# A change to a kernel

A Trainium2 kernel in Tile. Each change is traced through the code before it is run; then its result is given, and at the end why.

## The inputs

From the reference program:

~~~python
D_MODEL = 1024
BATCH = 1
SEQ = 512
DEPTH = 2
N_MIXERS = 2
N_ATTN_LAYERS = (DEPTH + 1) // 2
N_SSM_LAYERS = DEPTH // 2
HEAD_DIM = 64
ATTN_HEADS = D_MODEL // HEAD_DIM
ATTN_GROUPS = ((128, 1), (512, 4), (2048, 16))
N_ATTN_GROUPS = len(ATTN_GROUPS)
ATTN_WIDTH = ATTN_HEADS * HEAD_DIM
QKV_WIDTH = N_ATTN_GROUPS * 3 * ATTN_WIDTH
ALIBI_MAX_BIAS = 8.0
NEG_INF = -1e30
SSM_WIDTH = D_MODEL
SSM_GROUP_CH = 16
SSM_GROUPS = SSM_WIDTH // SSM_GROUP_CH
SSM_STATE = 64
SSM_DIRS = 2
SSM_DT_MIN = 1e-3
SSM_DT_MAX = 1e-1
FFN_HIDDEN = -(-8 * D_MODEL // (3 * 256)) * 256
NORM_EPS = 1e-6
kernel_name = "hybrid_dilated_attn_s5_encoder"
_drawn_inputs = setup_inputs
def setup_inputs(seed: int = 0) -> dict:
    key = jax.random.key(seed)
    ks = jax.random.split(key, 22)
    f32 = jnp.float32
    na, ns = N_ATTN_LAYERS, N_SSM_LAYERS
    g, p, c = SSM_GROUPS, SSM_STATE, SSM_GROUP_CH
    resid = (2 * DEPTH) ** -0.5
    def normal(k, shape, scale):
        return jax.random.normal(k, shape, f32) * scale
    def gain(k, shape):
        return 1.0 + 0.05 * jax.random.normal(k, shape, f32)
    return {
        "x": normal(ks[0], (BATCH, SEQ, D_MODEL), 1.0),
        "attn_norm": gain(ks[1], (na, D_MODEL)),
        "w_qkv": normal(ks[2], (na, D_MODEL, QKV_WIDTH), D_MODEL ** -0.5),
        "w_attn_out": normal(ks[3], (na, ATTN_WIDTH, D_MODEL), ATTN_WIDTH ** -0.5 * resid),
        "ssm_norm": gain(ks[4], (ns, D_MODEL)),
        "w_ssm_in": normal(ks[5], (ns, D_MODEL, SSM_WIDTH), D_MODEL ** -0.5),
        "a_re": -0.5 + 0.05 * jax.random.uniform(ks[6], (ns, SSM_DIRS, g, p), f32, -1.0, 1.0),
        "a_im": math.pi * jnp.arange(p, dtype=f32) + 0.05 * normal(ks[7], (ns, SSM_DIRS, g, p), 1.0),
        "log_dt": jax.random.uniform(ks[8], (ns, SSM_DIRS, g), f32,
                                     math.log(SSM_DT_MIN), math.log(SSM_DT_MAX)),
        "b_re": normal(ks[9], (ns, SSM_DIRS, g, p, c), (2 * c) ** -0.5),
        "b_im": normal(ks[10], (ns, SSM_DIRS, g, p, c), (2 * c) ** -0.5),
        "c_re": normal(ks[11], (ns, SSM_DIRS, g, c, p), p ** -0.5),
        "c_im": normal(ks[12], (ns, SSM_DIRS, g, c, p), p ** -0.5),
        "d_skip": normal(ks[13], (ns, SSM_WIDTH), 1.0),
        "w_glu": normal(ks[14], (ns, SSM_WIDTH, 2 * D_MODEL), SSM_WIDTH ** -0.5 * resid),
        "ffn_norm": gain(ks[15], (DEPTH, D_MODEL)),
        "w_ffn_in": normal(ks[16], (DEPTH, D_MODEL, 2 * FFN_HIDDEN), D_MODEL ** -0.5),
        "w_ffn_out": normal(ks[17], (DEPTH, FFN_HIDDEN, D_MODEL), FFN_HIDDEN ** -0.5 * resid),
        "final_norm": gain(ks[18], (D_MODEL,)),
    }
def setup_inputs(seed=0):
    import zlib
    import numpy as np
    out = dict(_drawn_inputs(seed))
    spreads = {}
    factors = {'attn_norm': 5.09,
     'ssm_norm': 32.164,
     'a_re': 200.0,
     'a_im': 2.877,
     'log_dt': 2.951,
     'b_re': 12.016,
     'b_im': 12.035,
     'c_re': 11.878,
     'c_im': 11.79,
     'ffn_norm': 4.906}
    for name, (base, spread) in spreads.items():
        noise = np.random.default_rng([zlib.crc32(name.encode()), seed]).standard_normal(out[name].shape)
        drawn = base * np.exp(spread * noise) if base else spread * noise
        out[name] = __import__('jax').numpy.asarray(drawn.astype(out[name].dtype))
    for name, factor in factors.items():
        out[name] = (out[name] * factor).astype(out[name].dtype)
    return out
~~~

## The kernel

This version passes the check below. Parts that the changes do not touch are left out, as marked.

~~~python
from contextlib import ExitStack
import numpy as np
import concourse.bass as bass
import concourse.tile as tile
from concourse import mybir
F32 = mybir.dt.float32
F32R = mybir.dt.float32r
ACTF = mybir.ActivationFunctionType
ALU = mybir.AluOpType
PSUM = bass.MemoryType.PSUM
P = 128
S = 512
D = 1024
KT = D // P
# ... lines 15 to 21 left out
def consts():
# ... lines 23 to 28 left out
        for T in range(2):
# ... lines 30 to 47 left out
    part = np.arange(128)
# ... lines 49 to 53 left out
def fv(ap):
    return ap.bitcast(F32)
class WStream:
# ... lines 57 to 60 left out
        self.lo_engine = k.nc.vector
# ... lines 62 to 80 left out
    def split_to(self, n):
        nc = self.k.nc
        while self.ns <= min(n, len(self.units) - 1):
            w = self.raw.pop(self.ns)
            a, b = w.shape[1], w.shape[2]
            hi = self.pool.tile([P, 1024], F32R, tag="whi", name="whi")
            lo = self.pool.tile([P, 1024], F32R, tag="wlo", name="wlo")
            hv, lv = (t[:, 0:a * b] for t in (hi, lo))
            wv = w.rearrange("p a b -> p (a b)")
            if self.ns in self.swap:
                src = w.rearrange("p a (g c) -> p a c g", c=16)
                h4, l4 = (t.rearrange("p (a c g) -> p a c g", a=a, c=16) for t in (hv, lv))
                nc.scalar.activation(out=h4, in_=src, func=ACTF.Copy)
                self.lo_engine.tensor_tensor(out=l4, in0=src, in1=fv(h4), op=ALU.subtract)
            else:
                nc.scalar.activation(out=hv, in_=wv, func=ACTF.Copy)
                self.lo_engine.tensor_tensor(out=lv, in0=wv, in1=fv(hv), op=ALU.subtract)
            self.hl[self.ns] = tuple(t.rearrange("p (a b) -> p a b", a=a) for t in (hv, lv))
            self.ns += 1
    def get(self, ahead=None):
        n = self.n
        self.n += 1
        self.load_to(n + self.la)
        self.split_to(n + (self.sa if ahead is None else ahead))
        return self.hl.pop(n)
# ... lines 106 to 130 left out
    def tile(self, shape, dt, tag, name):
        pool, tag = self.pools[self.n % len(self.pools)]
        self.n += 1
        return pool.tile(shape, dt, tag=tag, name=name)
# ... lines 135 to 140 left out
class Tables:
# ... lines 142 to 144 left out
        self.nc, self.a, self.ident, self.pool = k.nc, a, ident, pool
        self.rho, self.spare, self.ext = rho, [], None
# ... lines 147 to 153 left out
        self.z, self.C = {}, {}
# ... lines 155 to 160 left out
    def t(self, n, shape, bufs=1, tag=None):
# ... lines 162 to 170 left out
    def exp(self, x, out, em1=None):
        V = self.V
# ... lines 173 to 175 left out
        t, t2 = self.ext
        sc = [t[:, 128 * i:128 * i + n[0]] for i in range(4)]
        xc, nf, r, p = sc
        V.tensor_scalar(out=xc, in0=x, scalar1=-87.0, scalar2=88.0, op0=ALU.max, op1=ALU.min)
        V.tensor_scalar(out=nf, in0=xc, scalar1=self.LOG2E, scalar2=self.MAGIC, op0=ALU.mult, op1=ALU.add)
        V.tensor_scalar(out=nf, in0=nf, scalar1=self.MAGIC, scalar2=None, op0=ALU.subtract)
        V.scalar_tensor_tensor(out=r, in0=nf, scalar=-0.693359375, in1=xc, op0=ALU.mult, op1=ALU.add)
        V.scalar_tensor_tensor(out=r, in0=nf, scalar=2.12194440e-4, in1=r, op0=ALU.mult, op1=ALU.add)
        f = [1.0, 1.0 / 2, 1.0 / 6, 1.0 / 24, 1.0 / 120, 1.0 / 720, 1.0 / 5040]
        V.tensor_scalar(out=p, in0=r, scalar1=f[6], scalar2=None, op0=ALU.mult)
# ... lines 186 to 188 left out
        V.tensor_scalar(out=ii, in0=nf, scalar1=127.0, scalar2=8388608.0, op0=ALU.add, op1=ALU.mult)
# ... lines 190 to 193 left out
        V.scalar_tensor_tensor(out=out, in0=p, scalar=1.0, in1=p2, op0=ALU.add, op1=ALU.mult)
    def sincos(self, x, s, c, cm1):
        V = self.V
# ... lines 197 to 202 left out
        V.tensor_scalar(out=k_, in0=x, scalar1=1.0 / two_pi, scalar2=self.MAGIC, op0=ALU.mult, op1=ALU.add)
        V.tensor_scalar(out=k_, in0=k_, scalar1=self.MAGIC, scalar2=None, op0=ALU.subtract)
        V.scalar_tensor_tensor(out=r, in0=k_, scalar=-P1, in1=x, op0=ALU.mult, op1=ALU.add)
        V.scalar_tensor_tensor(out=r, in0=k_, scalar=-P2, in1=r, op0=ALU.mult, op1=ALU.add)
        V.scalar_tensor_tensor(out=r, in0=k_, scalar=-P3, in1=r, op0=ALU.mult, op1=ALU.add)
        V.tensor_scalar(out=r, in0=r, scalar1=0.25, scalar2=None, op0=ALU.mult)
        V.tensor_tensor(out=y2, in0=r, in1=r, op=ALU.mult)
        fs = [-1.0 / 6, 1.0 / 120, -1.0 / 5040, 1.0 / 362880]
        fc = [-1.0 / 2, 1.0 / 24, -1.0 / 720, 1.0 / 40320, -1.0 / 3628800]
        V.tensor_scalar(out=p, in0=y2, scalar1=fs[3], scalar2=None, op0=ALU.mult)
        for f in fs[2::-1]:
            V.scalar_tensor_tensor(out=p, in0=p, scalar=f, in1=y2, op0=ALU.add, op1=ALU.mult)
        V.scalar_tensor_tensor(out=s, in0=p, scalar=1.0, in1=r, op0=ALU.add, op1=ALU.mult)
        V.tensor_scalar(out=p, in0=y2, scalar1=fc[4], scalar2=None, op0=ALU.mult)
        for f in fc[3::-1]:
            V.scalar_tensor_tensor(out=p, in0=p, scalar=f, in1=y2, op0=ALU.add, op1=ALU.mult)
        V.tensor_scalar(out=c, in0=p, scalar1=1.0, scalar2=None, op0=ALU.add)
# ... lines 220 to 225 left out
    def loads(self):
        nc, a = self.nc, self.a
        self.ld = self.pool.tile([P, 512], F32, tag="tm2", name="ld")[0:64, 0:256].rearrange("p (i d s) -> p i d s", i=2, d=2)
# ... lines 229 to 241 left out
    def params(self):
        nc = self.nc
        ops = []
        V = self.V = Later(nc.vector, ops)
        ps = self.psb.tile([P, 2, 64], F32, tag="b", name="aps2")
# ... lines 247 to 249 left out
        are, aim, dt = (ps_[:, 64 * i:64 * i + 64] for i in range(3))
# ... lines 251 to 254 left out
        V.tensor_tensor(out=zz[:, 0:64], in0=are, in1=dt, op=ALU.mult)
        V.tensor_scalar(out=zz[:, 64:128], in0=zz[:, 0:64], scalar1=8.0, scalar2=None, op0=ALU.mult)
# ... lines 257 to 260 left out
        V.tensor_tensor(out=th[:, 0:64], in0=aim, in1=dt, op=ALU.mult)
# ... lines 262 to 276 left out
        V.tensor_tensor(out=pw[0][:, 0, :], in0=ez[:, 0:64], in1=cs[:, 0:64], op=ALU.mult)
        V.tensor_tensor(out=pw[1][:, 0, :], in0=ez[:, 0:64], in1=sn[:, 0:64], op=ALU.mult)
        t1 = self.scratch("pt1", 512)
        t1, t2, iv, lm1 = t1[:, 0:256], t1[:, 256:320], t1[:, 320:384], t1[:, 384:448]
        V.tensor_tensor(out=lm1, in0=em[:, 0:64], in1=cs[:, 0:64], op=ALU.mult)
        V.tensor_tensor(out=lm1, in0=lm1, in1=cm[:, 0:64], op=ALU.add)
        V.tensor_tensor(out=iv, in0=are, in1=are, op=ALU.mult)
        V.tensor_tensor(out=t2, in0=aim, in1=aim, op=ALU.mult)
        V.tensor_tensor(out=iv, in0=iv, in1=t2, op=ALU.add)
        V.reciprocal(out=iv, in_=iv)
# ... lines 287 to 315 left out
        self.Z = self.t("Z", [2, 4, 15, 16])
# ... lines 317 to 333 left out
        ps = self.psb.tile([P, 2, 128], F32, tag="b", name="cps")
        for i in range(2):
            nc.tensor.transpose(ps[:, i, :], ct[:, i].rearrange("p d s -> p (d s)"), self.ident)
        self.C[T] = self.t("C", [2, 8, 16], 2)
        nc.scalar.activation(out=self.C[T].rearrange("p i g c -> p i (g c)"), in_=ps, func=ACTF.Copy)
    def elem_ph(self, T, i):
# ... lines 340 to 343 left out
        lo = [self.AB[:, j, :, 0, 8 * T:8 * T + 8].rearrange("p k (g o) -> p g o k", o=1).to_broadcast(sh) for j in range(2)]
        hi = [self.AB[:, j, :, 1, 8 * T:8 * T + 8].rearrange("p k (g o) -> p g k o", o=1).to_broadcast(sh) for j in range(2)]
# ... lines 346 to 356 left out
        nc, V = self.nc, self.nc.vector
# ... lines 358 to 372 left out
    def elem_out(self, T, s):
        tt = self.nc.gpsimd.tensor_tensor
        g0 = 8 * T + 4 * s
        C = self.C[T][:, :, 4 * s:4 * s + 4]
# ... lines 377 to 382 left out
    def elem_z(self, T, s, i):
        nc = self.nc
        B, C = self.B[T, s], self.C[T][:, :, 4 * s:4 * s + 4]
# ... lines 386 to 392 left out
        ps = self.psb.tile([P, 2, 2, 128], F32, tag="b", name="tps")
# ... lines 394 to 399 left out
        ps = self.psb.tile([P, 240], F32, tag="b", name="eps")
# ... lines 401 to 422 left out
    def pieces(self):
# ... lines 424 to 433 left out
        for T in range(KT):
# ... lines 435 to 452 left out
def build(tc, a, out):
# ... lines 454 to 462 left out
    def qk_units(p, lo=0, hi=7):
# ... lines 464 to 484 left out
    for half in range(2):
# ... lines 486 to 494 left out
        for part in range(2):
# ... lines 496 to 505 left out
    LATE = range(4, KT)
# ... lines 507 to 516 left out
    with ExitStack() as ctx:
        left = ctx.enter_context(tc.tile_pool(name="const", bufs=1, side="left"))
        wpool = ctx.enter_context(tc.tile_pool(name="w", bufs=3, side="left"))
        right = ctx.enter_context(tc.tile_pool(name="hT", bufs=1, side="right"))
        ctx.enter_context(tc.manual_schedule())
        ws = WStream(k, units, swap, wpool, 3, 2)
# ... lines 523 to 527 left out
        ident = cst[:, 1032:1160]
# ... lines 529 to 536 left out
        def norm_tile(pool, i, m, src_psum=None):
            src = hT[m] if src_psum is None else src_psum
            hi = pool.tile([P, S], F32R, tag=f"hi{m}", name=f"xhi{m}")
            lo = pool.tile([P, S], F32R, tag=f"lo{m}", name=f"xlo{m}")
# ... lines 541 to 563 left out
        Xp = xs.enter_context(tc.tile_pool(name="X", bufs=1, side="right"))
# ... lines 565 to 568 left out
        at, atp = ExitStack(), ExitStack()
        ap_ = at.enter_context(tc.tile_pool(name="attn", bufs=1, side="left"))
        pss = atp.enter_context(tc.tile_pool(name="pss", bufs=2, space=PSUM))
        pst = atp.enter_context(tc.tile_pool(name="pst", bufs=2, space=PSUM))
# ... lines 573 to 591 left out
        for g, r0 in ((a["ssm_norm"], 0), (a["ffn_norm"], 8)):
# ... lines 593 to 596 left out
        def gain_cols(i):
            n, c0 = (8, 24)[i], (0, 8)[i]
            gp = pst.tile([P, S], F32, tag="pt", name="gtp")[:, 0:n]
# ... lines 600 to 659 left out
        def gemm_a(X, dst, wl=None, ks=range(KT), start=True, stop=True, hook=None):
            hi, lo = wl if wl is not None else ws.get()
            ks = list(ks)
            for kt in ks:
                if hook and kt == hook[0]:
                    hook[1]()
                for j, (w, x) in enumerate(((hi, X[kt][0]), (hi, X[kt][1]), (lo, X[kt][0]))):
                    nc.tensor.matmul(dst, w[:, kt, :], x, start=(start and kt == ks[0] and j == 0),
                                     stop=(stop and kt == ks[-1] and j == 2))
                bg.tick(3 * MM)
# ... lines 670 to 681 left out
                ps = pool.tile([P, S], F32, tag=tag, name="gps")
# ... lines 683 to 745 left out
        def emit_v(blk):
            for g in (1, 2):
                V = ap_.tile([P, 4, 4, 2, 64], F32R, tag=f"VB{g}", name=f"VB{g}")
                ps = [psg.tile([P, 2, 256], F32, tag="g", name="vps") for _ in range(2)]
                wl = [ws.get(), ws.get(ahead=1)]
                for rp in range(2):
                    for half in range(2):
                        hi, lo = wl[half]
# ... lines 754 to 763 left out
                        if rp == 1 and half == 0 and (g == 1 or blk == 0):
                            ws.split_to(ws.n + 1)
                    for r in (2 * rp, 2 * rp + 1):
                        pv = ps[rp][:, r % 2, :].rearrange("p (h e) -> p h e", e=64)
                        nc.scalar.activation(out=V[:, r, :, 0, :], in_=pv, func=ACTF.Copy, scale=rsc[:, r:r + 1])
                        nc.vector.scalar_tensor_tensor(out=V[:, r, :, 1, :], in0=pv, scalar=rsc[:, r:r + 1],
                                                       in1=fv(V[:, r, :, 0, :]), op0=ALU.mult, op1=ALU.subtract)
                if g == 2 and blk:
                    ws.split_to(ws.n + 1)
# ... lines 773 to 784 left out
        def sc1(h, bp):
            c = head(h)
            p, e = h // 2, h % 2
            QA, QB, QL = qk[p]["Q"]
# ... lines 789 to 804 left out
        def sc2(p, rp):
            cc = [head(2 * p + e) for e in range(2)]
            q = qk[p]
            pp = [pss.tile([P, 2, 256], F32, tag="s", name="sps") for e in range(2)]
            for j in range(2):
                r = 2 * rp + j
                cs = slice(r * 128, (r + 1) * 128)
                for i, (nq, nk) in enumerate((("q2", "k2"), ("q3", "k3"))):
                    for e in range(2):
                        rows = slice(64 * e, 64 * e + 64)
                        nc.tensor.matmul(pp[e][:, j, 128 * i:128 * i + 128], q[nq][rows, cs], q[nk][rows, cs],
                                         start=True, stop=True)
            for e, c in enumerate(cc):
                for j in range(2):
                    r = 2 * rp + j
                    nc.vector.tensor_tensor_reduce(out=c.P2[:, r, :], in0=pp[e][:, j, :], in1=dist23,
# ... lines 821 to 830 left out
        def weigh(h, part):
# ... lines 832 to 834 left out
            if part == 0:
# ... lines 836 to 840 left out
            elif part == 1:
                for k_ in range(2):
                    o = slice(4 * k_, 4 * k_ + 4)
                    nc.vector.tensor_tensor(out=w[:, o], in0=st[:, 16 + 4 * (1 - k_):20 + 4 * (1 - k_)], in1=st[:, o], op=ALU.subtract)
                nc.vector.tensor_scalar(out=w, in0=w, scalar1=80.0, scalar2=None, op0=ALU.min)
                nc.scalar.activation(out=w, in_=w, func=ACTF.Exp)
            elif part == 2:
# ... lines 848 to 854 left out
            else:
                for j in range(4):
                    nc.scalar.activation(out=c.P1[:, j, :], in_=c.P1[:, j, :], func=ACTF.Copy, scale=w[:, j:j + 1])
        def tr(h, t):
            c = head(h)
            ps = pst.tile([P, S], F32, tag="pt", name="ptp")
            if t < 2:
                pv = ps.rearrange("p (t r b i) -> p t r b i", t=2, r=4, b=2)
                for u in range(2):
                    m = 2 * t + u
                    bs = ((m, 1), (m + 1, 0)) if m < 3 else ((0, 0), (3, 1))
                    for x, (b, half) in enumerate(bs):
                        nc.tensor.transpose(pv[:, u, :, x, :], c.P1[:, b, half * 128:half * 128 + 128], ident)
            else:
                for u in range(2):
                    r = 2 * (t - 2) + u
                    for g in range(2):
                        nc.tensor.transpose(ps[:, u * 256 + g * 128:u * 256 + g * 128 + 128],
                                            c.P2[:, r, g * 128:g * 128 + 128], ident)
            PT = ap_.tile([P, 2, S], F32R, tag="PT", name="PT", bufs=3)
            nc.scalar.activation(out=PT[:, 0, :], in_=ps, func=ACTF.Copy)
            nc.vector.tensor_tensor(out=PT[:, 1, :], in0=ps, in1=fv(PT[:, 0, :]), op=ALU.subtract)
            c.PT[t] = PT
        def pv(h, t):
# ... lines 879 to 883 left out
            PT = c.PT.pop(t)
# ... lines 885 to 901 left out
            if t == 1:
                t1 = t1x[64 * e:64 * e + 64]
                nc.scalar.activation(out=t1, in_=c.o[64:128, :, 0:256], func=ACTF.Copy)
                nc.vector.tensor_tensor(out=t1, in0=c.o[0:64, :, 256:512], in1=t1, op=ALU.add)
                nc.vector.tensor_tensor(out=oT[p][64 * e:64 * e + 64, :].rearrange("p (b c) -> p b c", b=2),
                                        in0=c.o[0:64, :, 0:256], in1=t1, op=ALU.add)
# ... lines 908 to 912 left out
        def W(h):
            return [(c, lambda i=i: weigh(h, i)) for i, c in enumerate((1500, 1000, 1500, 1200))]
# ... lines 915 to 917 left out
        def mix(x, y):
            n = min(len(x), len(y))
            return [p for q in zip(x, y) for p in q] + x[n:] + y[n:]
        def scores(h):
            w, x = W(h), A(h + 1)
            v = W(h + 1)
            return A(h) + [w[0], x[0], w[1], x[1], w[2], v[0], w[3], v[1]]
        def values(h):
            return mix(B(h), W(h + 1)[2:]) + B(h + 1)
        spans = [[], [], scores(0) + values(0), scores(2) + values(2), scores(4), values(4), scores(6) + values(6),
                 scores(8), values(8), scores(10) + values(10), scores(12), values(12) + A(14)[0::2],
                 A(14)[1::2] + W(14)[:1] + A(15)]
        for st, pieces in zip(plan, spans):
            if st[0] == "qk":
                bg.span(pieces, 24 * MM * (st[3] - st[2]))
                emit_qk(*st[1:])
            else:
                bg.span(pieces, 96 * MM)
# ... lines 936 to 938 left out
        def sq_add(m, acc):
            sq = Yp.tile([P, S], F32, tag="sq", name="sq", bufs=1)
            if m == 0:
                nc.gpsimd.tensor_tensor(out=acc, in0=hT[m], in1=hT[m], op=ALU.mult)
            else:
                nc.gpsimd.tensor_tensor(out=sq, in0=hT[m], in1=hT[m], op=ALU.mult)
                nc.gpsimd.tensor_tensor(out=acc, in0=acc, in1=sq, op=ALU.add)
        def rs_begin(acc, pool, tag):
            ps = pool.tile([P, S], F32, tag=tag, name="msps")
            for r in range(4):
                nc.tensor.matmul(ps[:, r:r + 1], acc[:, r * 128:(r + 1) * 128], ones, start=True, stop=True)
            r_ = left.tile([P, 4], F32, tag="rcol", name="rcol", bufs=2)
            rs_col(ps[:, 0:4], r_)
            return r_
        def rs_end(r_, pool, tag):
            rB = left.tile([P, S], F32, tag="rsB", name="rsB2", bufs=1)
            rs_bcast(pool, tag, r_, rB)
            return rB
        XO = {}
        def xo(m, eng):
            hi = Xp.tile([P, S], F32R, tag=f"hi{m}", name=f"ohi{m}")
            lo = Xp.tile([P, S], F32R, tag=f"lo{m}", name=f"olo{m}")
            nc.scalar.activation(out=hi, in_=oT[m], func=ACTF.Copy)
            eng.tensor_tensor(out=lo, in0=oT[m], in1=fv(hi), op=ALU.subtract)
            XO[m] = (hi, lo)
        w, v = W(14), W(15)
        tailp = [w[1], v[0], w[2], v[1], w[3]] + values(14)
        for m in range(KT - 1):
            xo(m, nc.gpsimd if m else nc.vector)
            if m < 5:
                tailp.pop(0)[1]()
        first = []
        bg.span(tailp, 4 * (KT - 1) * 3 * MM - 3500)
        for m in range(4):
            wl = ws.get(ahead=min(1, 3 - m))
            ps = (psg, psg, pss, pss)[m].tile([P, S], F32, tag="ggss"[m], name="aps")
            if m == 0:
                for i, parts in enumerate((((0, 0), (1, 0)), ((0, 1),))):
                    for kt in range(KT - 1):
                        if (i, kt) == (0, 2):
                            after()
                        for w, x in parts:
                            nc.tensor.matmul(ps, wl[w][:, kt, :], XO[kt][x], start=(i, kt, w) == (0, 0, 0), stop=False)
                        bg.tick((2 - i) * MM)
            else:
                gemm_a(XO, ps, wl=wl, ks=range(KT - 1), stop=False)
            if m + 3 < 4:
                wk = ap_.tile([P, S], F32R, tag="q2", name="wk", bufs=2)[:, 0:256].rearrange("p (l c) -> p l c", l=2)
                for l in range(2):
                    nc.gpsimd.tensor_copy(wk[:, l, :], fv(wl[l][:, KT - 1, :]))
                wl = [wk[:, l:l + 1, :] for l in range(2)]
            first.append((wl, ps))
        bg.span([], 1)
        xo(KT - 1, nc.vector)
        for wl, ps in first:
            for j, (w, x) in enumerate(((0, 0), (0, 1), (1, 0))):
                nc.tensor.matmul(ps, wl[w][:, wl[w].shape[1] - 1, :], XO[KT - 1][x], start=False, stop=(j == 2))
        at.close()
        Yp = ctx.enter_context(tc.tile_pool(name="Y", bufs=1, side="left"))
        f0 = ExitStack()
        acc = Yp.tile([P, S], F32, tag="acc", name="acc", bufs=1)
        tbx = ExitStack()
        tb = tbx.enter_context(tc.tile_pool(name="tab", bufs=1, side="left"))
        dram = ctx.enter_context(tc.tile_pool(name="dram", bufs=1, space=bass.MemoryType.DRAM))
        tabs = Tables(k, a, cst, ident, tb, dram, left.tile([P, 64], F32, name="rho"))
        tabs.loads()
        total = (KT - 5) * 24 * MM - 48 * MM + 2 * (HALF * 2 * 24 + KT * HALF * 3) * MM * 0.925
        Y = []
        for m in range(KT):
            if m == 4:
                atp.close()
                psf = Cycle(((psg, "g"),) * 2 + ((f0.enter_context(tc.tile_pool(name="psf", bufs=2, space=PSUM)), "f"),) * 2)
                psb = f0.enter_context(tc.tile_pool(name="psb", bufs=2, space=PSUM))
                tabs.ptm = f0.enter_context(tc.tile_pool(name="ptm", bufs=1, space=PSUM))
                tabs.pbb = f0.enter_context(tc.tile_pool(name="pbb", bufs=1, space=PSUM))
                tabs.psb = psb
                bg.span(tabs.pieces(), total)
            if m < 4:
                ps = first[m][1]
                ws.split_to(ws.n + min(m, 1))
            else:
                ps = psf.tile([P, S], F32, tag="f", name="aps")
                bg.hold = m == KT - 1
                gemm_a(XO, ps)
                bg.hold = False
            nc.vector.tensor_tensor(out=hT[m], in0=ps, in1=hT[m], op=ALU.add)
            Y.append(norm_tile(Yp, 1, m))
            sq_add(m, acc)
        os_.close()
        xs.close()
        def ffn_in(hp, ep, psp, X, st, lo_, hi_, off, hid, pool_mult):
            def evac(j, gp, up):
                rB = st["rB"]
                g = ep.tile([P, S], F32, tag="g", name="g", bufs=2)
                u = ep.tile([P, S], F32, tag="u", name="u", bufs=2)
                nc.vector.tensor_tensor(out=g, in0=gp, in1=rB, op=ALU.mult)
                nc.scalar.activation(out=g, in_=g, func=ACTF.Silu)
                nc.vector.tensor_tensor(out=u, in0=up, in1=rB, op=ALU.mult)
                eng = nc.gpsimd if pool_mult else nc.vector
                eng.tensor_tensor(out=u, in0=u, in1=g, op=ALU.mult)
                hi = hp.tile([P, S], F32R, tag=f"hh{j - off}", name="hh")
                lo = hp.tile([P, S], F32R, tag=f"hl{j - off}", name="hl")
                nc.scalar.activation(out=hi, in_=u, func=ACTF.Copy)
                nc.vector.tensor_tensor(out=lo, in0=u, in1=fv(hi), op=ALU.subtract)
                hid[j] = (hi, lo)
            late = []
            for j in range(lo_, hi_):
                gp = psp.tile([P, S], F32, tag="f", name="gps2")
                if st["rB"] is None and not late:
                    up = psp.tile([P, S], F32, tag="f", name="ups")
                    both = [(ws.get(ahead=1), gp), (ws.get(ahead=1), up)]
                    bg.hold = True
                    for wl, o in both:
                        gemm_a(X, o, wl=wl, ks=range(KT - 1), stop=False)
                    r_ = rs_begin(*st["acc"])
                    for wl, o in both:
                        gemm_a(X, o, wl=wl, ks=[KT - 1], start=False)
                    bg.hold = False
                    late.append((j, gp, up))
                    continue
                def finish():
                    st["rB"] = rs_end(r_, *st["acc"][1:])
                    evac(*late.pop())
                gemm_a(X, gp, hook=(2, finish) if late else None)
                up = psp.tile([P, S], F32, tag="f", name="ups")
                gemm_a(X, up)
                evac(j, gp, up)
        def silu_state(acc, pool, tag):
            return {"rB": None, "acc": (acc, pool, tag)}
        hp0 = f0.enter_context(tc.tile_pool(name="hid0", bufs=1, side="right"))
        e0 = f0.enter_context(tc.tile_pool(name="e0", bufs=1, side="right"))
        st = silu_state(acc, psb, "b")
        hid = {}
        Z = []
        acc2 = Yp.tile([P, S], F32, tag="acc", name="acc2", bufs=1)
        ld = {}
        tbx2 = []
        def load_tab(T, *names):
            for n in names:
                shape, src = {"Ti": ([8, 2, 128], tabs.TinD[T]), "ph": ([2, S], tabs.PhD[T]), "Bt": ([2, 8, 128], tabs.BD[T]),
                              "Mt": ([8, 128], tabs.MD[T].rearrange("l c g x -> (l c) g x"))}[n]
                t = tbx2[0].tile([P] + shape, F32, tag=n, name=n, bufs=2)
                nc.sync.dma_start(out=t, in_=src)
                ld.setdefault(T, {})[n] = t
        stx = ExitStack()
        for half in range(2):
            ffn_in(hp0, e0, psf, Y, st, half * HALF, (half + 1) * HALF, half * HALF, hid, False)
            for m in range(KT):
                ps = psf.tile([P, S], F32, tag="f", name="fps")
                hs_ = [hid[half * HALF + i] for i in range(HALF)]
                gemm_a(hs_[:8], ps, stop=False)
                gemm_a(hs_[8:], ps, ks=range(HALF - 8), start=False)
                if half == 0:
                    nc.vector.tensor_tensor(out=hT[m], in0=ps, in1=hT[m], op=ALU.add)
                else:
                    t = e0.tile([P, S], F32, tag="g", name="hn", bufs=2)
                    nc.vector.tensor_tensor(out=t, in0=ps, in1=hT[m], op=ALU.add)
                    nc.scalar.activation(out=hT[m].rearrange("p (h r j) -> p r h j", h=2, r=4),
                                         in_=t.rearrange("p (r j h) -> p r h j", h=2, r=4), func=ACTF.Copy)
                    Z.append(norm_tile(Yp, 2, m))
                    sq_add(m, acc2)
                if half == 1 and m == 3:
                    bg.span([], 1)
                    tbx.close()
                    tbx2.append(stx.enter_context(tc.tile_pool(name="stab", bufs=1, side="left")))
                if half == 1 and m >= 3 and m < 7:
                    load_tab((m - 3) // 2, *(("Mt", "Bt"), ("Ti", "ph"))[m % 2])
        f0.close()
# ... lines 1107 to 1114 stand in the diff
        for t in Us:
            nc.vector.memset(t[:, :, 0:1], 0.0)
            nc.vector.memset(t[:, :, 65:66], 0.0)
        rr = [sp.tile([P, 8, 64], F32, name=f"rr{i}") for i in range(2)]
        for t in rr:
            nc.vector.memset(t[:, :, 0:1], 0.0)
        xs_ = {}
        vt = {}
        def s_v(T, g):
            Ti = ld[T]["Ti"]
            U = Us[T % 3]
            if g == 0:
                vt[T] = pV.tile([P, 2, 8, 64], F32, tag="V", name="V")
            V = vt[T]
            us_ = (U[:, g, 0:64], bass.AP(tensor=U.tensor, offset=U.offset + 66 * g + 65, ap=[list(U.ap[0]), [-1, 64]]))
            for ri in range(2):
                for d in range(2):
                    nc.tensor.matmul(V[64 * d:64 * d + 64, ri, g, :], Ti[:, g, ri, 64 * d:64 * d + 64], us_[d],
                                     start=(g == 0), stop=(g == 7))
# ... lines 1134 to 1161 stand in the diff
                xx[T].append(x)
        xx = {}
        def s_R(T):
            R = []
            for i, x in enumerate(xx.pop(T)):
                r = sp.tile([P, 8, 64], F32, tag=f"x{i}", name=f"x{i}", bufs=1)
                nc.scalar.activation(out=r[0:64], in_=x[0:64].rearrange("p (g j) -> p g j", g=8), func=ACTF.Copy)
                b = x[64:128]
                nc.scalar.activation(out=r[64:128], func=ACTF.Copy,
                                     in_=bass.AP(tensor=b.tensor, offset=b.offset + 63, ap=[list(b.ap[0]), [64, 8], [-1, 64]]))
                R.append(r)
            xs_[T] = R
        yps = {}
        ysb = {}
        yT = {}
        def s_out(T, q):
            Bt, Mt = ld[T]["Bt"], ld[T]["Mt"]
            U = Us[T % 3]
            if q == 0:
                yps[T] = pY.tile([P, 4, 8, 16], F32, tag="y", name="yps")
            y = yps[T]
            R = xs_[T]
            for i in range(3):
                for gp in range(2):
                    g = q + 4 * gp
                    o = y[64 * gp:64 * gp + 64, q].rearrange("p l c -> p (l c)")
                    if i == 0:
                        nc.tensor.matmul(o, U[:, g, 1:65], Mt[:, g, :], start=True, stop=False)
                    else:
                        nc.tensor.matmul(o, R[i - 1][:, g, :], Bt[:, i - 1, g, :], start=False, stop=(i == 2))
        def s_gelu(T):
            if T % 2 == 0:
# ... lines 1194 to 1223 stand in the diff
            nc.vector.tensor_tensor(out=us[T], in0=ps, in1=rB, op=ALU.mult)
        def s_move(T, lo_=0, hi_=8):
# ... lines 1226 to 1278 stand in the diff
            for part in range(2):
                ps = p1.tile([P, S], F32, tag="f", name="pe")
                gemm_a(yT, ps, wl=tuple(w[:, :, part * 128:part * 128 + 128] for w in (hi, lo)), ks=range(4))
# ... lines 1282 to 1333 stand in the diff
            nc.vector.tensor_tensor(out=hT[m], in0=hT[m], in1=sg, op=ALU.add)
            X3.append(norm_tile(Yp, 3, m))
            sq_add(m, acc3)
        s0.close()
        stx.close()
        f1 = ExitStack()
        e1 = f1.enter_context(tc.tile_pool(name="e1", bufs=1, side="left"))
        hp1 = f1.enter_context(tc.tile_pool(name="hid1", bufs=1, side="left"))
        pA = [(f1.enter_context(tc.tile_pool(name=f"psA{i}", bufs=2, space=PSUM)), "f") for i in range(2)]
        pA = Cycle((pA[0], pA[0], pA[1], pA[1]))
        pB = f1.enter_context(tc.tile_pool(name="psB", bufs=1, space=PSUM))
        fn = a["final_norm"]
        hrow = [e1.tile([P, D], F32, name=f"hr{q}") for q in range(4)]
        def h_tr(q, half):
            ps = pB.tile([P, S], F32, tag=f"t{q}", name="hps")
            for i in range(4):
                m = half * 4 + i
                nc.tensor.transpose(ps[:, i * 128:(i + 1) * 128], hT[m][:, q * 128:(q + 1) * 128], ident)
            nc.scalar.activation(out=hrow[q][:, half * 512:half * 512 + 512], in_=ps, func=ACTF.Copy)
        st = silu_state(acc3, pB, "t0")
        hid = {}
        bg.span([(440, lambda q=q, h_=h_: h_tr(q, h_)) for q in range(4) for h_ in range(2)], HT * 48 * MM * 0.8)
        ffn_in(hp1, e1, pA, X3, st, 0, HT, 0, hid, True)
        bg.span([], 1)
        gfin = [Yp.tile([P, S], F32, tag=tg, name="gfin", bufs=1) for tg in ("acc", "sq")]
        for i in range(2):
            nc.scalar.dma_start(out=gfin[i], in_=bass.AP(tensor=fn.tensor, offset=fn.offset + i * S, ap=[[0, P], [1, S]]))
        ssum = cols[:, 32:40].rearrange("p (q h) -> p q h", q=4)
        ov = out.rearrange("(j l) d -> l j d", l=8)
        def fin_half(q, fh, ps):
            hv = hrow[q][:, fh * 512:fh * 512 + 512]
            nc.vector.tensor_tensor(out=hv, in0=ps, in1=hv, op=ALU.add)
            sq = e1.tile([P, S], F32, tag="g", name="fsq", bufs=2)
            nc.scalar.activation(out=sq, in_=hv, func=ACTF.Square, accum_out=ssum[:, q, fh:fh + 1])
            if fh == 0:
                nc.gpsimd.tensor_tensor(out=hv, in0=hv, in1=gfin[0], op=ALU.mult)
        def fin_tok(q):
# ... lines 1371 to 1380 left out
            nc.scalar.activation(out=h0, in_=h0, func=ACTF.Copy, scale=r_)
# ... lines 1382 to 1385 left out
        for fh in range(2):
            pool_, tg = ((pA, ["f"] * 4), (pB, ["t0", "t1", "t2", "t3"]))[fh]
            ps = [pool_.tile([P, S], F32, tag=tg[q], name="ops2") for q in range(4)]
            def mms(q, w, kp):
                for kk in range(2):
                    kt = 2 * kp + kk
                    xh, xl = (x[:, q * 128:(q + 1) * 128] for x in hid[kt])
                    for j, (x, ww) in enumerate(((xh, w[0]), (xh, w[1]), (xl, w[0]))):
# ... lines 1394 to 1396 left out
            for kp in range(NK - last):
                w = ws.get()
                for q in range(4):
                    mms(q, w, kp)
            if last:
                wl = [ws.get() for _ in range(last)]
                for q in range(4):
                    for i in range(last):
                        mms(q, wl[i], NK - last + i)
# ... lines 1406 to 1429 left out
~~~

## The check

Each version is built for the chip and then run in the instruction-level simulator with its race detector on. The run must end, and the outputs must be finite and agree with the reference within bounds. A version can fail by a data race, a semaphore race, a deadlock, NaN or inf, wrong values, a read of memory that it has not written, or a refusal by the build. The simulator fills memory that was never written with NaN and refuses most reads of bytes that still belong to an earlier tile. Tile gives a tile its slot at its first write; tiles of one tag take their slots in the order in which the code first writes them, while other ready work may be reordered; a deadlock over slots is found when the kernel is built. The race detector takes semaphore waits and drains, with what follows from them, as order. Queue order serves between TensorE's matmuls and transposes, except in the row-tile case below; on another engine it does not order a compute instruction's write after an earlier compute instruction's read, whatever the distance. It also counts as data races, when nothing orders them, two engines on one PSUM bank and 32-partition quadrant, reads included; two matmuls from different row tiles of one tiling mode into one bank and quadrant; and two Pool instructions in which different Q7 cores both read or both write the same 16 partitions, the cores being counted from each operand's start partition. A wait on an engine's compute instruction covers its earlier compute instructions. Most reads of SBUF or PSUM bytes last written under another tensor's name are refused, padding included.

## Change 1, to the kernel above

~~~diff
--- before.py
+++ after.py
@@ -1107,8 +1107,8 @@
         gs.close()
         s0 = ExitStack()
         sp = s0.enter_context(tc.tile_pool(name="ssm", bufs=1, side="right"))
-        pV = s0.enter_context(tc.tile_pool(name="psV", bufs=1, space=PSUM))
-        pY = s0.enter_context(tc.tile_pool(name="psY", bufs=2, space=PSUM))
+        pV = s0.enter_context(tc.tile_pool(name="psV", bufs=2, space=PSUM))
+        pY = s0.enter_context(tc.tile_pool(name="psY", bufs=1, space=PSUM))
         pT = s0.enter_context(tc.tile_pool(name="psT", bufs=1, space=PSUM))
         p1 = s0.enter_context(tc.tile_pool(name="ps1", bufs=2, space=PSUM))
         Us = [sp.tile([P, 576], F32, name=f"U{i}")[:, 0:528].rearrange("p (g j) -> p g j", g=8) for i in range(3)]
@@ -1134,28 +1134,29 @@
         def s_rho(T):
             v = tabs.rho[:, 8 * T:8 * T + 8].rearrange("p (g o) -> p g o", o=1)
             nc.scalar.activation(out=rr[T % 2][:, :, 1:64], in_=v.to_broadcast([P, 8, 63]), func=ACTF.Copy)
-        def s_scan(T):
+        def s_pre(T):
             ph = ld[T]["ph"]
             C, Sn = ph[:, 0, :], ph[:, 1, :]
             rho = rr[T % 2].rearrange("p g j -> p (g j)")
-            V = vt.pop(T)
-            Vr, Vi = (V[:, i].rearrange("p g j -> p (g j)") for i in range(2))
-            tl = lambda n, b=1: sp.tile([P, S], F32, tag=n, name=n, bufs=b)
+            Vr, Vi = (vt[T][:, i].rearrange("p g j -> p (g j)") for i in range(2))
             W = []
             for A_, B_, op in ((Vr, Vi, ALU.add), (Vi, Vr, ALU.subtract)):
-                t1, t2 = tl("t1", 2), tl("t2", 2)
+                t1, t2 = (sp.tile([P, S], F32, tag=n, name=n, bufs=2) for n in ("t1", "t2"))
                 nc.vector.tensor_tensor(out=t1, in0=A_, in1=C, op=ALU.mult)
                 nc.vector.tensor_tensor(out=t2, in0=B_, in1=Sn, op=ALU.mult)
                 nc.gpsimd.tensor_tensor(out=t1, in0=t1, in1=t2, op=op)
                 W.append(t1)
-            Q = []
-            for i in range(2):
-                q = W[i]
-                nc.vector.tensor_tensor_scan(out=q, data0=rho, data1=W[i], initial=0.0, op0=ALU.mult, op1=ALU.add)
-                Q.append(q)
+            for q, w in zip((Vr, Vi), W):
+                nc.vector.tensor_tensor_scan(out=q, data0=rho, data1=w, initial=0.0, op0=ALU.mult, op1=ALU.add)
+        def s_post(T):
+            ph = ld[T]["ph"]
+            C, Sn = ph[:, 0, :], ph[:, 1, :]
+            Q = [vt[T][:, i].rearrange("p g j -> p (g j)") for i in range(2)]
+            vt.pop(T)
             xx[T] = []
             for i, (A_, B_, op) in enumerate(((Q[0], Q[1], ALU.subtract), (Q[1], Q[0], ALU.add))):
-                x, t2 = Yp.tile([P, S], F32, tag=("sq", "acc")[i], name="xx", bufs=1), tl("t2", 2)
+                x = Yp.tile([P, S], F32, tag=("sq", "acc")[i], name="xx", bufs=1)
+                t2 = sp.tile([P, S], F32, tag="t2", name="t2", bufs=2)
                 nc.vector.tensor_tensor(out=x, in0=A_, in1=C, op=ALU.mult)
                 nc.vector.tensor_tensor(out=t2, in0=B_, in1=Sn, op=ALU.mult)
                 nc.gpsimd.tensor_tensor(out=x, in0=x, in1=t2, op=op)
@@ -1194,30 +1195,38 @@
                 ysb[T // 2] = sp.tile([P, 8, 2, 4, 16], F32, tag="ys", name="ys", bufs=1)
             nc.scalar.activation(out=ysb[T // 2][:, :, T % 2], in_=yps.pop(T).rearrange("p q l c -> p l q c"),
                                  func=ACTF.Gelu_apprx_tanh)
-        def s_tr(t2):
-            yt = pT.tile([P, 8, 2, 64], F32, tag="yt", name="yt")
-            for l in range(8):
-                nc.tensor.transpose(yt[:, l].rearrange("p g j -> p (g j)"),
-                                    ysb[t2][:, l].rearrange("p t q c -> p (t q c)"), ident)
-            for gp in range(2):
-                hi = sp.tile([P, 8, 64], F32R, name=f"yh{t2}{gp}")
-                lo = sp.tile([P, 8, 64], F32R, name=f"yl{t2}{gp}")
-                nc.scalar.activation(out=hi, in_=yt[:, :, gp, :], func=ACTF.Copy)
-                nc.vector.tensor_tensor(out=lo, in0=yt[:, :, gp, :], in1=fv(hi), op=ALU.subtract)
-                yT[2 * t2 + gp] = tuple(x.rearrange("p l j -> p (l j)") for x in (hi, lo))
-        def V_pieces(T):
+        def s_tr(t2, half):
+            yt = pT.tile([P, 4, 128], F32, tag="yt", name="yt")
+            y = ysb[t2].rearrange("p l t q c -> p l (t q c)")[:, 4 * half:4 * half + 4]
+            for l in range(4):
+                nc.tensor.transpose(yt[:, l], y[:, l], ident)
+            nc.scalar.activation(out=y, in_=yt, func=ACTF.Copy)
+            if half == 1:
+                y = ysb[t2].rearrange("p l t q c -> p l (t q c)")
+                for gp in range(2):
+                    hi = sp.tile([P, 8, 64], F32R, name=f"yh{t2}{gp}")
+                    lo = sp.tile([P, 8, 64], F32R, name=f"yl{t2}{gp}")
+                    nc.scalar.activation(out=hi, in_=y[:, :, 64 * gp:64 * gp + 64], func=ACTF.Copy)
+                    nc.vector.tensor_tensor(out=lo, in0=y[:, :, 64 * gp:64 * gp + 64], in1=fv(hi), op=ALU.subtract)
+                    yT[2 * t2 + gp] = tuple(x.rearrange("p l j -> p (l j)") for x in (hi, lo))
+        def s_V(T):
             s_rho(T)
-            p = [(350, lambda g=g: s_v(T, g)) for g in range(8)]
-            c, f = p[-1]
-            return p[:-1] + [(c, lambda: (f(), s_scan(T)))]
-        def O_pieces(T):
-            p = [(846, lambda q=q: s_out(T, q)) for q in range(4)]
-            c, f = p[-1]
-            r = p[:-1] + [(c, lambda: (f(), s_gelu(T)))]
-            return r
-        def run(pieces):
-            for c, f in pieces:
-                f()
+            for g in range(8):
+                s_v(T, g)
+            if T + 2 < KT:
+                load_tab(T + 2, "Ti")
+            s_pre(T)
+        def s_O(T):
+            s_R(T)
+            for q in range(4):
+                s_out(T, q)
+            s_gelu(T)
+            if T + 3 < KT:
+                s_move(T + 3)
+            if T + 2 < KT:
+                load_tab(T + 2, "Mt", "Bt")
+        def s_ph(T):
+            load_tab(T + 2, "ph")
         us = {}
         def s_u(T, ps, rB):
             us[T] = sp.tile([P, S], F32, tag="u", name="u", bufs=2)
@@ -1226,53 +1235,15 @@
             for l in range(lo_, hi_):
                 nc.sync.dma_start(out=Us[T % 3][112 - 16 * l:128 - 16 * l, :, 1:65], in_=us[T][:, 64 * l:64 * l + 64])
         ws.lo_engine = nc.gpsimd
-        late = []
-        for T in range(KT):
-            if T == 2:
-                ps = pT.tile([P, 8, 2, 64], F32, tag="yt", name="sps2")[:, 0:4].rearrange("p a b c -> p (a b c)")
-            else:
-                ps = p1.tile([P, S], F32, tag="f", name="sps2")
-            if T == 0:
-                ps0, r0 = ps, []
-                gemm_a(Z, ps)
-                continue
-            if T == 1:
-                ps1 = ps
-                gemm_a(Z, ps, hook=(2, lambda: r0.append(rs_begin(acc2, pY, "y"))))
-                continue
-            if T == 2:
-                def first():
-                    r0.append(rs_end(r0.pop(), pY, "y"))
-                    for i, p_ in enumerate((ps0, ps1)):
-                        s_u(i, p_, r0[0])
-                        s_move(i)
-                gemm_a(Z, ps, hook=(1, first))
-                rB = r0[0]
-            else:
-                gemm_a(Z, ps)
-            run(late)
-            if T > 2:
-                s_R(T - 3)
-            late = []
-            s_u(T, ps, rB)
-            if T == 2:
-                s_move(T)
-            run(V_pieces(T - 2))
-            load_tab(T, "Ti")
-            if T > 2:
-                load_tab(T - 1, "ph")
-                run(O_pieces(T - 3))
-                s_move(T)
-                load_tab(T - 1, "Mt", "Bt")
-                if T % 2 == 0:
-                    late.append((0, lambda T=T: s_tr((T - 3) // 2)))
-        ws.lo_engine = nc.vector
-        early = []
-        def glu_early(pool, tag, ks=range(6), hook=None, **kw):
-            wl = ws.get(**kw)
-            ps = pool.tile([P, S], F32, tag=tag, name="pe")
-            gemm_a(yT, ps, wl=wl, ks=ks, stop=False, hook=hook)
-            early.append((wl, ps))
+        gps, rB = {}, []
+        def s_g(T, part=None, hook=None):
+            if part != 1:
+                gps[T] = (ws.get(), (pT if T == 2 else p1).tile([P, S], F32, tag="yt" if T == 2 else "f", name="sps2"))
+            wl, ps = gps[T]
+            ks = {None: range(KT), 0: range(KT // 2), 1: range(KT // 2, KT)}[part]
+            gemm_a(Z, ps, wl=wl, ks=ks, start=part != 1, stop=part != 0, hook=hook)
+        def s_su(T):
+            s_u(T, gps.pop(T)[1], rB[0])
         parts = {}
         def glu_part(m):
             hi, lo = ws.get()
@@ -1282,52 +1253,47 @@
                 t = Yp.tile([P, S], F32, tag=("hi", "lo")[part] + str(m), name="gpart")
                 nc.scalar.activation(out=t, in_=ps, func=ACTF.Copy)
                 parts[m, part] = t
-        ws.lo_engine = nc.gpsimd
-        s_R(KT - 3)
-        run(V_pieces(KT - 2))
-        load_tab(KT - 1, "ph")
-        glu_part(LATE[0])
-        run(O_pieces(KT - 3))
-        load_tab(KT - 1, "Mt", "Bt")
-        glu_part(LATE[1])
-        s_R(KT - 2)
-        run(V_pieces(KT - 1))
-        glu_part(LATE[2])
-        s_tr(2)
-        run(O_pieces(KT - 2))
+                yield
+        r0 = []
+        def first():
+            rB.append(rs_end(r0.pop(), pY, "y"))
+            for i in range(2):
+                s_su(i)
+                s_move(i)
+        def run(*fs):
+            for f in fs:
+                f[0](*f[1:])
+        fill = [glu_part(m) for m in LATE]
+        s_g(0)
+        s_g(1, hook=(2, lambda: r0.append(rs_begin(acc2, pY, "y"))))
+        s_g(2, hook=(1, first))
+        run((s_su, 2), (s_move, 2), (s_g, 3, 0), (s_V, 0), (s_g, 3, 1), (s_su, 3), (s_post, 0), (s_V, 1), (s_g, 4),
+            (s_ph, 0), (s_O, 0), (s_su, 4), (s_post, 1), (s_V, 2),
+            (s_g, 5, 0), (s_ph, 1), (s_g, 5, 1), (s_O, 1), (s_su, 5), (s_post, 2), (s_V, 3),
+            (s_tr, 0, 0), (s_ph, 2), (s_g, 6, 0), (s_tr, 0, 1), (s_post, 3), (s_g, 6, 1), (s_su, 6), (s_V, 4), (s_O, 2),
+            (s_ph, 3), (s_post, 4), (s_g, 7, 0), (s_O, 3), (s_g, 7, 1), (s_su, 7), (s_V, 5),
+            (s_tr, 1, 0), (s_ph, 4), (s_O, 4), (s_tr, 1, 1), (s_post, 5), (s_V, 6),
+            (next, fill[0]), (s_ph, 5), (next, fill[0]), (s_O, 5), (s_post, 6), (s_V, 7), (s_tr, 2, 0),
+            (next, fill[1]), (s_tr, 2, 1), (s_post, 7), (next, fill[1]), (s_O, 6), (next, fill[2]), (next, fill[2]))
         ws.lo_engine = nc.vector
-        glu_part(LATE[3])
-        s_R(KT - 1)
-        run(O_pieces(KT - 1))
-        glu_early(p1, "f", ahead=1)
-        s_tr(KT // 2 - 1)
-        glu_early(p1, "f", ahead=1)
+        run((s_O, 7), (next, fill[3]), (s_tr, 3, 0), (next, fill[3]), (s_tr, 3, 1))
         Yl = [yT[q] for q in range(KT)]
         acc3 = Yp.tile([P, S], F32, tag="acc", name="acc3", bufs=1)
         X3 = []
-        def glu_mm(pool, tag):
-            if early:
-                wl, ps = early.pop(0)
-                gemm_a(Yl, ps, wl=wl, ks=range(6, KT), start=False)
-                if early:
-                    ws.split_to(ws.n + 1)
+        for m in range(KT):
+            pp = pV.tile([P, 2, 8, 64], F32, tag="V", name="pg").rearrange("p i g j -> p i (g j)")
+            pp = [pp[:, i] for i in range(2)]
+            if m in LATE:
+                wl = ws.get()
+                for part in range(2):
+                    gemm_a(Yl[4:], pp[part], wl=tuple(w[:, :, part * 128:part * 128 + 128] for w in wl), ks=range(4))
+                    t = parts.pop((m, part))
+                    nc.vector.tensor_tensor(out=t, in0=pp[part], in1=t, op=ALU.add)
+                    pp[part] = t
             else:
-                ps = pool.tile([P, S], F32, tag=tag, name="pg")
-                gemm_a(Yl, ps)
-            return ps
-        for m in range(KT):
-            if m in LATE:
-                wl, pp = ws.get(), []
                 for part in range(2):
-                    ps = (pY, p1)[part].tile([P, S], F32, tag="yf"[part], name="pg")
-                    gemm_a(Yl[4:], ps, wl=tuple(w[:, :, part * 128:part * 128 + 128] for w in wl), ks=range(4))
-                    t = parts.pop((m, part))
-                    nc.vector.tensor_tensor(out=t, in0=ps, in1=t, op=ALU.add)
-                    pp.append(t)
-                pa, pg = pp
-            else:
-                pa = glu_mm(pY, "y")
-                pg = glu_mm(p1, "f")
+                    gemm_a(Yl, pp[part])
+            pa, pg = pp
             sg = sp.tile([P, S], F32, tag="u", name="sg", bufs=2)
             nc.scalar.activation(out=sg, in_=pg, func=ACTF.Sigmoid)
             nc.vector.tensor_tensor(out=sg, in0=pa, in1=sg, op=ALU.mult)
~~~

### Trace

1. Hunks in order.
 - Pools: `psV` goes from 1 to 2 bufs, and `psY` from 2 to 1.
 - `s_scan` is split into `s_pre` (ends with scans that write into the PSUM tile `vt[T]`) and `s_post` (reads it and makes `x` in Yp tags `sq`/`acc`, bufs=1).
 - `s_tr` becomes two halves with a one-bank `yt`, copying the transposed result back into `ysb` in place. `s_V`, `s_O` and `s_ph` replace the piece lists.
 - The T loop becomes `s_g`, `s_su` and one hand-written `run(...)` list; `glu_part` becomes a generator.
 - The GLU loop takes its accumulators from `pV`, and the `early` path goes.

2. PSUM space. `V` is 2·8·64 = 1024 fp32, or 2 banks; with 2 bufs that is 4. `y` takes 1, `yt` (4·128 = 512 fp32) takes 1, and `f` takes 2. The total is 8 of 8 banks, so it fits.

3. Can `psY` with one buffer serve `rs_begin` and then `rs_end`? `silu_state(acc3, pB, "t0")` sends the same pair through a pool with `bufs=1` in the unchanged part. `yps` follows in the same tag, and each `s_O` ends with its gelu read. This closes.

4. Operands of the scans. `out=q` is a PSUM fp32 view, `data0=rho` and `data1=w` are SBUF, and all start at partition 0. VectorE may write 4-byte types to PSUM. `Vr` and `Vi` are last read by the multiplies that precede the scans, and Tile tracks those reads. In `s_post` each multiply has one PSUM input (`A_` or `B_`) and one SBUF input. Legal.

5. `V` slots. Order of makers and last readers: V0, post0, V1, post1, V2, post2, V3, post3, V4, post4, V5, post5, V6, post6, V7, post7, then `pg`. At most two are live.

6. Tables (2 bufs each). `Ti` for T+2 is loaded after the `s_v` calls of T, and `Mt`/`Bt` for T+2 after the `s_out` calls of T. `s_ph(T)` comes after `s_post(T)` for T = 0, 1, 2, 3, 4, 5, and before `s_V(T+2)` each time; for example `(s_ph, 3)` precedes `(s_V, 5)`. T = 0 and 1 come from the m = 3..6 loads. This closes.

7. `us` and `Us`. `s_su(3)` precedes `s_O(0)`, which moves 3; su4 precedes O1, su5 precedes O2, su6 precedes O3, and su7 precedes O4. With two `u` slots, u5 needs u3 moved (O0, earlier) and u7 needs u5 moved (O2, earlier). `s_V(5)` follows O2, `s_V(6)` follows O3 and `s_V(7)` follows O4. All are in order.

8. Accumulation and weights. `s_g(3, 0)` has start=True, stop=False over kt 0..3; `s_g(3, 1)` has start=False, stop=True over 4..7. The interleaved `s_V(0)` writes other banks. No `ws.get` falls between the two parts, and none falls between the two `next` calls of any generator. The unit order stays eight Z units, four LATE first halves, then the m loop. Each generator yields twice and is advanced twice. `yT[0..3]` exist after `(s_tr, 1, 1)`, before `fill[0]`. This closes.

9. `x` slots, one each in `sq` and `acc`. Does every `s_post(T)` come after `s_R(T-1)`, which is the start of `s_O(T-1)`? post1 after O0: yes. post2 after O1: yes. post3: the list has `(s_post, 3)` and only later `(s_O, 2)`, so no. post4 comes before `(s_O, 3)`, and post7 before `(s_O, 6)`. At those sites the VectorE write of the new `x` must wait for ScalarE copies that stand later in the code. Looking at ScalarE between post3 and `s_R(2)`: only `s_rho(4)`, which needs the scans of T=2, already earlier. So ScalarE could reach `s_R(2)` without VectorE, and no cycle follows if each engine simply keeps code order. It would be a cycle only under one strict global order.

10. `ys` slot: `ysb[T // 2] = sp.tile(..., tag="ys", name="ys", bufs=1)`, made in `s_gelu` for even T. Each new one needs all reads of the former finished. For T=2 the list has `(s_tr, 0, 1)` before `(s_O, 2)`: good. For T=6, `(s_tr, 2, 1)` comes before `(s_O, 6)`: good.

11. For T=4 the list reads `(s_tr, 1, 0), (s_ph, 4), (s_O, 4), (s_tr, 1, 1)`. `s_O(4)` ends in `s_gelu(4)`, whose ScalarE activation is the first write of `ysb[2]`. The sole slot then holds `ysb[1]`, which `s_tr(1, 1)` still uses: four TensorE transposes, the in-place `nc.scalar.activation(out=y, in_=yt, ...)`, two ScalarE `hi` copies and two VectorE `lo` subtracts.

12. Does this only delay, as in step 9? The writer is ScalarE and several of the missing accesses are also ScalarE, placed after it. The Trainium skill's PSUM page states that the ScalarE queue is strict FIFO. In code order the gelu waits for the release of `ysb[1]`; the release waits for ScalarE copies behind the gelu. That is a cycle.

13. Could the scheduler lift `s_tr(1, 1)` above the gelu? It depends on nothing in `s_O(4)`: `yt` is freed by `s_tr(1, 0)`'s copy. A freely reordering scheduler could therefore escape. But the whole kernel stands inside `ctx.enter_context(tc.manual_schedule())`, which points to the written order being the issue order. How it treats a blocked first write is not printed.

14. In-place copy in `s_tr`: the four transposes read columns of half `half`, the copy writes the same columns after them, and half 1 reads the whole tile after both copies. Shapes are 4×128 on both sides, and the `hi` view 8×64 matches the old `yt[:, :, gp, :]`. Values agree.

15. GLU loop: `pp[0]` and `pp[1]` lie in separate banks of one `V` tile. For LATE, `t` is added in SBUF. `sg` takes tag `u` after all moves. No fault.

16. Weighing. Data, banks, tables and values hold together. The `ys` slot requested at `s_gelu(4)` before `s_tr(1, 1)` gives a self-wait on ScalarE under the written order, and the three `x` inversions add to the risk under a strict global order. Only reordering by the scheduler would escape it. The forecast is a slot deadlock found at build.

Verdict before the run: it deadlocks (chance of passing: 27 in 100).

### Result

The version deadlocked.

~~~text
DeadlockException: Deadlock detected!
Tile ys_10415 (needed by I-10416, InstActivation from kernel.py::1196) is waiting for a slot of tag 'ys' (without tag= or offset=, a tile's tag is its name) of pool 'ssm' (bufs=1); all of that tag's slots are held by ys_10218.
Tile ph_10527 (needed by I-10528, InstDMACopy from kernel.py::1081) is waiting for a slot of tag 'ph' (without tag= or offset=, a tile's tag is its name) of pool 'stab' (bufs=2); all of that tag's slots are held by ph_10232, ph_10382.
If the tiles on a line above must be live at the same time, raise bufs= for their tag or give some of them another tag.
  line 1392, in kernel: with tile.TileContext(nc) as tc:
~~~

## Trying a fix

Steps 11 and 12 found it: `ys_10415` is `ysb[2]`, first written by `s_gelu(4)`, and `ys_10218` is `ysb[1]`. The `ph_10527` line follows from it: `s_ph(5)` waits for `s_post(5)`, stuck behind `s_tr(1, 1)`. That half must precede `s_O(4)`.

~~~diff
--- before.py
+++ after.py
@@ -1273,5 +1273,5 @@
             (s_tr, 0, 0), (s_ph, 2), (s_g, 6, 0), (s_tr, 0, 1), (s_post, 3), (s_g, 6, 1), (s_su, 6), (s_V, 4), (s_O, 2),
             (s_ph, 3), (s_post, 4), (s_g, 7, 0), (s_O, 3), (s_g, 7, 1), (s_su, 7), (s_V, 5),
-            (s_tr, 1, 0), (s_ph, 4), (s_O, 4), (s_tr, 1, 1), (s_post, 5), (s_V, 6),
+            (s_tr, 1, 0), (s_ph, 4), (s_tr, 1, 1), (s_O, 4), (s_post, 5), (s_V, 6),
             (next, fill[0]), (s_ph, 5), (next, fill[0]), (s_O, 5), (s_post, 6), (s_V, 7), (s_tr, 2, 0),
             (next, fill[1]), (s_tr, 2, 1), (s_post, 7), (next, fill[1]), (s_O, 6), (next, fill[2]), (next, fill[2]))
~~~

`ysb[1]` is complete after `s_O(3)`, so both halves can finish before `s_gelu(4)` takes the slot. The other two changes of `ys` already have this order. No space is added. `s_post(5)` still follows `s_O(4)`, so `x` and `ph` can be released. The inversion of `s_post(7)` and `s_O(6)` remains, but ScalarE can reach `s_R(6)` without VectorE. A later hidden fault, in the GLU loop or the PSUM scans, is the remaining risk. Chance of passing: 84 in 100.

The patched version passed the check.

The run confirms that the `ys` wait was the fault and that the `ph` wait followed from it; the patched version was not run on a chip. The patch cures the fault and keeps the change. It gives up having `(s_tr, 1, 1)` trail `(s_O, 4)`. The other place to mend is `bufs=1` of tag `ys`: a second buffer takes 4 KiB more per partition, and whether that fits was not run.

## Why change 1 failed

The deciding rule, from the message and the code: under `manual_schedule`, in a one-slot tag, those last users that run on the engine of the next first write, or wait for later work on it, must be written before that write. In the kernel before the change, `run(late)` ran `s_tr(1)` before `O_pieces(4)`, so the old tile was read out first.

On a chip. The build stops while the instructions are being ordered, so no program exists and nothing reaches a chip.

The trace in hindsight. Steps 10 to 12 decided it: the slot of `ys`, the inverted pair and the ScalarE self-wait. Step 11 is loose in saying that `s_O(4)` ends in `s_gelu(4)`, since `s_move(7)` and `load_tab(6, ...)` follow it, which changes nothing here. Step 3 is loose in the same way: the gelu is not the last call of `s_O` for T up to 5, but it is the last use of `yps`, so the one buffer of `psY` still serves. Step 13 left open whether the scheduler would lift `s_tr(1, 1)`; the first result shows that it did not. The `x` inversions of step 9 are still in the patched version, which passed, so they only delay, as that step argued, and the added risk in step 16 was none. The trace did not foresee the `ph` line, a consequence.

To carry over. When a hand-written call list replaces a loop under `manual_schedule`, check for each one-slot tag that every last user of the old tile that runs on the engine of the next first write, or waits for later work on it, is listed before the call that makes that write.
